# A change to a kernel

A Trainium2 kernel in raw Bass. Each change is traced through the code before it is run; then its result is given, and at the end why.

## The inputs

From the reference program:

~~~python
D_MODEL = 1024
BATCH = 1
SEQ = 256
DEPTH = 2
EPS = 1e-6
HEAD_DIM = 64
Q_BLOCK = 128
LRU_WIDTH = 512
LRU_BLOCKS = 8
LRU_BLOCK = LRU_WIDTH // LRU_BLOCKS
CONV_WIDTH = 4
LRU_C = 8.0
NSA_HEADS = 8
NSA_KV_GROUPS = 2
NSA_HPG = NSA_HEADS // NSA_KV_GROUPS
CMP_LEN = 32
CMP_STRIDE = 16
CMP_HIDDEN = 128
SLC_LEN = 64
SLC_TOPN = 8
WIN = 512
FORCE_SCORE = 1e4
DSA_HEADS = 16
DSA_KV_HEADS = 2
DSA_HPG = DSA_HEADS // DSA_KV_HEADS
IDX_HEADS = 8
IDX_DIM = 64
IDX_TOPK_MAX = 256
D_FF = -(-8 * D_MODEL // (3 * 256)) * 256
NSA_Q = NSA_HEADS * HEAD_DIM
NSA_KV = NSA_KV_GROUPS * HEAD_DIM
IN0_SIZES = (LRU_WIDTH, LRU_WIDTH, NSA_Q, NSA_KV, NSA_KV, NSA_KV, NSA_KV, NSA_KV, NSA_KV, NSA_HEADS * 3)
IN0 = sum(IN0_SIZES)
MIX0 = LRU_WIDTH + NSA_Q
IN1_SIZES = (DSA_HEADS * HEAD_DIM, DSA_KV_HEADS * HEAD_DIM, DSA_KV_HEADS * HEAD_DIM, IDX_HEADS * IDX_DIM, IDX_DIM, IDX_HEADS)
IN1 = sum(IN1_SIZES)
MIX1 = DSA_HEADS * HEAD_DIM
CTX_LEN = 256
GRID_W = 64
SGU_HEADS = 4
def setup_inputs(seed=0):
    out = dict(first_inputs(seed))
    for name, value in second_inputs(seed + 1).items():
        if name != "x":
            out[name + "_2"] = value
    return out
def setup_inputs(seed=0):
    import zlib
    import numpy as np
    out = dict(_drawn_inputs(seed))
    spreads = {}
    factors = {'l0_norm_mix': 3.662,
     'l0_norm_ffn': 3.116,
     'l0_mod_b': 3.351,
     'l0_conv_b': 5.316,
     'l0_lru_ba': 8.0,
     'l0_lru_bx': 8.0,
     'l0_cmp_pe_k': 6.521,
     'l0_cmp_w1_k': 2.673,
     'l1_norm_mix': 3.104,
     'l1_norm_ffn': 3.239,
     'l1_mod_b': 3.961,
     'ctx_2': 3.563,
     'b_ada_2': 4.067,
     'sgu_norm_2': 8.0,
     'b_sgu_2': 8.0,
     'q_lora_norm_2': 8.0,
     'kv_lora_norm_2': 8.0,
     'q_norm_2': 8.0,
     'k_norm_2': 8.0}
    for name, (base, spread) in spreads.items():
        noise = np.random.default_rng([zlib.crc32(name.encode()), seed]).standard_normal(out[name].shape)
        drawn = base * np.exp(spread * noise) if base else spread * noise
        out[name] = __import__('jax').numpy.asarray(drawn.astype(out[name].dtype))
    for name, factor in factors.items():
        out[name] = (out[name] * factor).astype(out[name].dtype)
    return out
~~~

## The kernel

This version passes the check below. Parts that the changes do not touch are left out, as marked.

~~~python
from contextlib import ExitStack
import numpy as np
import concourse.bass as bass
from concourse import mybir
F32 = mybir.dt.float32
ACT = mybir.ActivationFunctionType
ALU = mybir.AluOpType
X = mybir.AxisListType.X
P = 128
D = 1024
DC = D // P
T = 256
NT = T // P
F = 2816
FC = F // P
EPS = 1e-6
HD = 64
TAKEN = -3e38
NEG = -1e30
FLOOR = -1e20
LRU = 512
LC = LRU // P
CMP_LEN, CMP_STRIDE = 32, 16
NBLK = (T - CMP_LEN) // CMP_STRIDE + 1
TOPK = min(256, T // 4)
IDX_HEADS = 8
NE, CAP, DE = 16, 2 * T // 16, 512
GE = P // CAP
NG = NE // GE
MH, NOPE, ROPE = 4, 128, 64
QKD = NOPE + ROPE
SLOTS = 6
SLOT = 4096
C_DFTN, C_DFTD = 0, 1024
C_CMP = C_DFTD + 256
C_CAUSAL = C_CMP + NT * 256
C_IDENT = C_CAUSAL + P
C_IOTA = C_IDENT + P
C_ROPE = C_IOTA + CAP
C_END = C_ROPE + 2 * T + P
VEC_NAMES = [
# ... lines 42 to 46 left out
VEC_ROWS = {"l0_mod_b": 48, "l1_mod_b": 48, "l0_norm_mix": 8, "l0_norm_ffn": 8, "l1_norm_mix": 8,
# ... lines 48 to 50 left out
HEAD_VECS = {"q_nope": ("q_norm_2", 0, NOPE), "q_rope": ("q_norm_2", NOPE, ROPE),
             "k_nope": ("k_norm_2", 0, NOPE), "k_rope": ("k_norm_2", NOPE, ROPE)}
def ffn_pieces(layer, extra):
    out, extra = [], list(extra)
    steps = -(-F // 512)
    per = -(-len(extra) // steps)
    for s in range(steps):
        out += [("wg", layer, s), ("wu", layer, s), ("wd", layer, s)]
        out += extra[:per]
        del extra[:per]
    return out
def ada_after(extra):
    out, step = {}, -1
    for key in ffn_pieces(0, extra):
        step += key[0] == "wg"
        if key[0] == "ada":
            f = min(4 * step + 3, FC - 1)
            out[f] = out.get(f, 0) + 1
    return out
def ada(matrix, first=0, end=12):
    return [("ada", matrix, s) for s in range(first, end)]
ADA_AT = {
    "start": ada(0, 0, 4),
    "lru": ada(0, 4, 8),
    "attention0": ada(0, 8, 12) + ada(1, 0, 4),
    "ffn0": ada(1, 4, 12) + ada(2, 0, 4),
    "norm1": ada(2, 4, 5),
    "attention1": ada(2, 5, 12) + ada(3, 0, 1),
    "ffn1": ada(3, 1, 12),
}
def weight_pieces():
# ... lines 82 to 98 left out
def program(nc, A):
    ctx = ExitStack()
    with ctx:
        def sb(name, cols):
            return ctx.enter_context(nc.sbuf_tensor(name, [P, cols], F32))
        def sem(name):
            return ctx.enter_context(nc.semaphore(name))
# ... lines 106 to 117 left out
        SCR = 19456
        scr = sb("scr", SCR)
        banks = [ctx.enter_context(nc.psum_tensor(f"bank{i}", [P, 512], F32)) for i in range(8)]
        def v3(t, o, a, b):
            return t[:, o:o + a * b].rearrange("p (a b) -> p a b", a=a)
# ... lines 123 to 137 left out
        def vec(name, c=0, n=1):
            return vecs[:, vcol[name] + c:vcol[name] + c + n]
        MODO = [0, 48, 96, 192]
        def mod(matrix, seg, c, n=1, cond=0):
            if matrix < 2:
                o = MODO[matrix] + seg * 8 + c
                return mods[:, o:o + n]
            o = MODO[matrix] + (seg * 8 + c) * 2 + cond
            return mods[:, o:o + 2 * n - 1:2] if n > 1 else mods[:, o:o + 1]
        def ac(i, c=0, n=1):
            return acol[:, i * 8 + c:i * 8 + c + n]
# ... lines 149 to 153 left out
        def dmas_of(key):
            if key[0] == "out" and key[1:] == (0, 1) or key[0] == "out" and key[1] == 1:
                return 2
            if key[0] == "moe" and key[2] == 2:
                return GE
            return n_dma.get(key[0], 1)
# ... lines 160 to 163 left out
        def slot(k):
            return ring[:, (k % SLOTS) * SLOT:(k % SLOTS + 1) * SLOT]
# ... lines 166 to 170 left out
        pe_to_dve, dve_read = sem("pe_to_dve"), sem("dve_read")
        pe_to_act, act_read = sem("pe_to_act"), sem("act_read")
        pe_phase, act_phase, dve_phase = sem("pe_phase"), sem("act_phase"), sem("dve_phase")
        dve_chain, act_chain = sem("dve_chain"), sem("act_chain")
# ... lines 175 to 180 left out
        ada_rows, ada_copied = sem("ada_rows"), sem("ada_copied")
        ada_cols, ada_read = sem("ada_cols"), sem("ada_read")
        gu_ready, silu_ready, act_ready = sem("gate_up_ready"), sem("silu_ready"), sem("act_ready")
        acc_ready = sem("acc_ready")
        scores_ready, negmax_ready, exp_done = sem("scores_ready"), sem("negmax_ready"), sem("exp_done")
        probs_ready, turned, turned_copied = sem("probs_ready"), sem("turned"), sem("turned_copied")
        index_added = sem("index_added")
        xs_ready, gu_done, hid_silu, hid_ready = sem("xs_ready"), sem("gu_done"), sem("hid_silu"), sem("hid_ready")
        hid_turned, hid_copied, y_ready, y_read = sem("hid_turned"), sem("hid_copied"), sem("y_ready"), sem("y_read")
        class Arena:
            def __init__(self, at=0):
                self.at = at
            def take(self, *shape):
                n = 1
                for s in shape:
                    n *= s
                ap = scr[:, self.at:self.at + n]
                self.at += n
                assert self.at <= SCR, self.at
                if len(shape) == 2:
                    ap = ap.rearrange("p (a b) -> p a b", a=shape[0])
                elif len(shape) == 3:
                    ap = ap.rearrange("p (a b c) -> p a b c", a=shape[0], b=shape[1])
                return ap
# ... lines 205 to 301 left out
        def source(key):
            kind = key[0]
            def cols(w, o, n):
                return [((0, P), (0, DC * n), w[:, o:o + n].rearrange("(c p) n -> p c n", p=P))]
            if kind == "ada":
                m, s = key[1:]
                w = A[f"l{m}_mod_w"] if m < 2 else A["w_ada_2"][m - 2]
# ... lines 309 to 355 left out
        def moe_source(layer, kind, group, s, j):
            name = ("w_gate_2", "w_up_2", "w_down_2")[kind]
            w = A[name][layer].rearrange("(g e) (s p) n -> g e s p n", e=GE, p=P)
            if kind < 2:
                return w[group, j, 2 * s:2 * s + 2].rearrange("s p n -> p s n")
            return w[group, j, s]
        @block.sync
        def _(sp):
# ... lines 364 to 377 left out
            for n, (a, first, m) in HEAD_VECS.items():
                o = vcol[n] - 2 * P
                for copy in range(P // m):
                    sp.dma_start(vec_rows[o:o + 2, 2, copy * m:(copy + 1) * m], A[a][:, first:first + m])\
                        .then_inc(loads, 16)
            for i, n in enumerate(("l0_cmp_pe_k", "l0_cmp_pe_v")):
# ... lines 384 to 389 left out
            def load_rows(layer):
                sp.dma_start(sgu_gain, A["sgu_norm_2"][layer:layer + 1, :].to_broadcast([P, 256]))\
                    .then_inc(row_loads, 16)
                for h in range(MH):
                    lo = h % 2 * HD
                    sp.dma_start(sgu_bias[lo:lo + HD, h // 2, :],
                                 A["b_sgu_2"][layer, h:h + 1, :].to_broadcast([HD, P])).then_inc(row_loads, 16)
# ... lines 397 to 417 left out
                    if len(src.shape) == 3:
                        dst = dst.rearrange("p (a b) -> p a b", a=src.shape[1])
                    sp.dma_start(dst, src).then_inc(slot_loaded[k % SLOTS], 16)
                k += 1
                if key == ("mla", 0) \
                        and ("mla", 0) not in pieces[:k - 1]:
                    sp.wait_ge(ada_cols, 48)
                    for l in range(2):
                        sp.dma_start(v3(wrt, l * P, DC, NE),
                                     A["w_router_2"][l].rearrange("(c p) n -> p c n", p=P))\
                            .then_inc(row_loads, 16)
                    load_rows(0)
                if key == ("mla", 1) and pieces[k - 3][0] == "moe":
                    sp.wait_ge(slots_released, k - 2)
                    load_rows(1)
            sp.wait_ge(out_copied, DC // 2)
            sp.dma_start(A["out"][0].rearrange("(t p) d -> p t d", p=P), tok_in[:, :, :]).then_inc(stored, 16)
            sp.wait_ge(stored, 16)
        N_LOADS = 16 * (1 + sum(len(n) for n in VEC_NAMES) + 6 + 4 + 2 + 1)
        LAYERS = 2
        def nsa_units():
            return [(qt, c, g) for qt in range(NT) for c in range(4) for g in range(2)]
        def dsa_units():
            return [(qt, cp, g) for qt in range(NT) for cp in range(4) for g in range(2)]
        def mla_units():
            return [(qt, h) for qt in range(NT) for h in range(MH)]
        @block.tensor
        def _(pe):
            n = {"dve": 0, "act": 0, "columns_read": 0, "piece": 0, "phase": 0, "ln": 0, "unit": 0, "ada": 0, "gu": 0,
                 "squares": 0, "h": 0, "turned": 0, "from_act": 0, "from_dve": 0}
            ada_log = []
            owed = []
            def mm(out, lhsT, rhs, start=True, stop=True, signal=None):
                ins = nc.tensor.matmul(out, lhsT, rhs, start=start, stop=stop, skip_group_check=True)
                if signal is not None:
                    ins.then_inc(signal, 1)
                elif owed:
                    owed.pop(0)
                    ins.then_inc(slots_released, 1)
                return ins
            def turn(out, in_, signal=None):
                k = in_.shape[0]
                ins = nc.tensor.transpose(out, in_, ident[0:k, 0:k])
                if signal is not None:
                    ins.then_inc(signal, 1)
                return ins
            def barrier():
                n["phase"] += 1
                pe.drain().then_inc(pe_phase, 1)
                pe.wait_ge(act_phase, n["phase"])
                pe.wait_ge(dve_phase, n["phase"])
            def from_dve():
                n["from_dve"] += 1
                pe.wait_ge(dve_made_for_pe, n["from_dve"])
            def from_act():
                n["from_act"] += 1
                pe.wait_ge(act_made_for_pe, n["from_act"])
            def bank_for_dve():
                k = n["dve"]
                n["dve"] += 1
                if k >= 2:
                    pe.wait_ge(dve_read, k - 1)
                return banks[k % 2]
            def bank_for_act():
                k = n["act"]
                n["act"] += 1
                if k >= 2:
                    pe.wait_ge(act_read, k - 1)
                if n["turned"] > n["columns_read"]:
                    pe.wait_ge(ada_read, n["turned"])
                    n["columns_read"] = n["turned"]
                return banks[2 + k % 2]
            def use(key):
                k = n["piece"]
                assert pieces[k] == key, (pieces[k], key)
                n["piece"] += 1
                pe.wait_ge(slot_loaded[k % SLOTS], landed[k])
                return slot(k)
            def release():
                owed.append(1)
            def settle():
                while owed:
                    owed.pop(0)
                    pe.drain().then_inc(slots_released, 1)
            def norm(sq, modulated=True):
                b = bank_for_dve()
                for c in range(DC):
                    n["squares"] += 1
                    pe.wait_ge(squares_ready, n["squares"])
                    mm(b[:, 0:T], ones[:, :], sq[:, c, :], start=(c == 0), stop=(c == DC - 1),
                       signal=pe_to_dve if c == DC - 1 else None)
                if modulated:
                    n["h"] += 1
            def wait_h(c):
                pe.wait_ge(h_ready, (n["h"] - 1) * DC + c + 1)
            def to_T(out, w, o, m, h=hT, signal=None):
                for c in range(DC):
                    mm(out, w[:, c, o:o + m], h[:, c, :], start=(c == 0), stop=(c == DC - 1),
                       signal=signal if c == DC - 1 else None)
            def to_tok(out, w, o, m, t, h=hT, signal=None):
                for c in range(DC):
                    mm(out, h[:, c, t * P:(t + 1) * P], w[:, c, o:o + m], start=(c == 0),
                       stop=(c == DC - 1), signal=signal if c == DC - 1 else None)
            def ada_columns():
                k = n["ada"] - 1
                matrix, s = ada_log[-1]
                lo, m = (0, 1) if matrix < 2 else (1, 2)
                pe.wait_ge(ada_copied, k + 1)
                if k >= 1:
                    pe.wait_ge(ada_read, k)
                for j in range(4):
                    mm(banks[3][:, j * m:(j + 1) * m], brow[:, (k % 2) * 512 + j * P:(k % 2) * 512 + (j + 1) * P],
                       selector[:, lo:lo + m], signal=ada_cols if j == 3 else None)
            def ada_pieces(keys, turn_last=True):
                for key in keys:
                    w = use(key).rearrange("p (c n) -> p c n", c=DC)
                    k = n["ada"]
                    if k >= 1:
                        pe.wait_ge(ada_copied, k)
                    for c in range(DC):
                        j = c % 4
                        mm(banks[2][32 * j:32 * j + 32, :], csil[:, c, :], w[:, c, :], start=(c < 4),
                           stop=(c >= 4), signal=ada_rows if c == DC - 1 else None)
                    release()
                    if n["ada"] > n["turned"]:
                        ada_columns()
                        n["turned"] += 1
                    n["ada"] += 1
                    ada_log.append(key[1:])
                if turn_last and n["ada"] > n["turned"]:
                    ada_columns()
                    n["turned"] += 1
            def accumulate(out_bank0, lhs, rhs, first, last):
                for c in range(DC):
                    b = banks[out_bank0 + c // 2]
                    mm(b[:, (c % 2) * T:(c % 2 + 1) * T], lhs[:, c * P:(c + 1) * P], rhs,
                       start=first and c % 2 == 0, stop=last,
                       signal=acc_ready if last and c == DC - 1 else None)
            def mixed():
                pe.wait_ge(dve_read, n["dve"])
                pe.wait_ge(exp_done, n["unit"])
                pe.wait_ge(turned_copied, n["unit"])
            def out_proj(keys, y):
                for half, key in enumerate(keys):
                    w = use(key).rearrange("p (c n) -> p c n", c=4)
                    for k in range(4):
                        accumulate(4, w[:, k, :], y[:, half * 4 + k, :], half == 0 and k == 0,
                                   half == 1 and k == 3)
                    release()
            def ffn(layer, extra):
                keys = ffn_pieces(layer, extra)
                steps = -(-F // 512)
                def down(f, wdp, k, rel):
                    pe.wait_ge(act_ready, f_base + f + 1)
                    accumulate(4, wdp[:, k, :], actT[:, f % 4, :], f == 0, f == FC - 1)
                    if rel:
                        release()
                f_base = n["gu"]
                at = 0
                for s in range(steps):
                    nf = min(4, FC - 4 * s)
                    wg = use(("wg", layer, s))[:, 0:DC * nf * P].rearrange("p (c n) -> p c n", c=DC)
                    wu = use(("wu", layer, s))[:, 0:DC * nf * P].rearrange("p (c n) -> p c n", c=DC)
                    for k in range(nf):
                        f = 4 * s + k
                        b = banks[(f_base + f) % 2]
                        if f >= 2:
                            pe.wait_ge(act_ready, f_base + f - 1)
                        elif f == 0:
                            pe.wait_ge(dve_read, n["dve"])
                        for c in range(DC):
                            if f == 0:
                                wait_h(c)
                            mm(b[:, 0:T], wg[:, c, k * P:(k + 1) * P], hT[:, c, :], start=(c == 0),
                               stop=(c == DC - 1))
                        for c in range(DC):
                            mm(b[:, T:2 * T], wu[:, c, k * P:(k + 1) * P], hT[:, c, :],
                               start=(c == 0), stop=(c == DC - 1),
                               signal=gu_ready if c == DC - 1 else None)
                        if k > 0:
                            if k == 1:
                                wd = use(("wd", layer, s))[:, 0:nf * D].rearrange("p (c n) -> p c n", c=nf)
                            down(f - 1, wd, k - 1, False)
                    release()
                    release()
                    down(4 * s + nf - 1, wd, nf - 1, True)
                    at += 3
                    mods_ = []
                    while at < len(keys) and keys[at][0] == "ada":
                        mods_.append(keys[at])
                        at += 1
                    ada_pieces(mods_, s == steps - 1)
                n["gu"] += FC
                settle()
            def attention(N, S, V, n_blocks, pt_, pr_, fill=()):
                u0 = n["unit"]
                for i in range(N + 2):
                    if i < N:
                        u = u0 + i
                        if u >= 2:
                            pe.wait_ge(exp_done, u - 1)
                        S(i, banks[4 + u % 2])
                    if 1 <= i <= N:
                        u = u0 + i - 1
                        pe.wait_ge(probs_ready, u + 1)
                        if u >= 2:
                            pe.wait_ge(turned_copied, u - 1)
                        nb = n_blocks(i - 1)
                        for b in range(nb):
                            turn(banks[6 + u % 2][:, b * P:(b + 1) * P],
                                 pr_[:, u % 2, b * P:(b + 1) * P], turned if b == nb - 1 else None)
                    if i >= 2:
                        u = u0 + i - 2
                        pe.wait_ge(turned_copied, u + 1)
                        V(i - 2, pt_[:, u % 2, :])
                    if fill and i % 2 == 1 and i // 2 < len(fill):
                        ada_pieces([fill[i // 2]], i // 2 == len(fill) - 1)
                n["unit"] += N
            pe.wait_ge(loads, N_LOADS)
            from_dve()
            b = bank_for_dve()
            for t in range(3):
                rows = third_rows if t == 2 else sum(VEC_ROWS[m] for m in VEC_NAMES[t])
                turn(b[:, t * P:t * P + rows], vec_rows[0:rows, t, :])
            for i in range(2):
                turn(b[:, 384 + i * 32:416 + i * 32], pe_rows[:, i * P:(i + 1) * P],
                     pe_to_dve if i == 1 else None)
            for src in (tok_in, tok_in2):
                for c in range(DC):
                    b = bank_for_dve() if c % 2 == 0 else b
                    for t in range(NT):
                        turn(b[:, (c % 2) * T + t * P:(c % 2) * T + (t + 1) * P],
                             src[:, t, c * P:(c + 1) * P], pe_to_dve if c % 2 and t == 1 else None)
            from_act()
            ada_pieces(ADA_AT["start"])
            norm(hT)
            w = use(("in0", 1)).rearrange("p (c n) -> p c n", c=DC)
            for c in range(DC):
                wait_h(c)
            for m in range(LC):
                b = bank_for_dve()
                to_T(b[:, 0:T], w, m * P, P, signal=pe_to_dve)
            release()
# ... lines 661 to 746 left out
            def S(i, b):
                qt, c, g = units[i]
                nk, lo = (qt + 1) * P, g * HD
                for s, kk in enumerate((ks0, kw0)):
                    mm(b[:, s * nk:(s + 1) * nk], q0[lo:lo + HD, c, qt * P:(qt + 1) * P],
                       kk[lo:lo + HD, 0:nk], start=(s == 0), stop=False)
                for s in range(2):
                    mm(b[:, (s + 1) * nk - P:(s + 1) * nk], ident, causal, start=False, stop=True,
                       signal=scores_ready if s else None)
            def V(i, ptu):
                qt, c, g = units[i]
                lo, nb = g * HD, qt + 1
                if g == 0:
                    bank[0] = bank_for_dve()
                o = bank[0][lo:lo + HD, 0:P]
                h = 4 * g + c
                mm(o, vc[32 * c:32 * c + NBLK, g, :],
                   pcT[32 * c:32 * c + NBLK, g, qt * P:(qt + 1) * P], start=True, stop=False)
                for s, vt in enumerate((vs0, vw0)):
                    for k in range(nb):
                        last = s == 1 and k == nb - 1
                        mm(o, vt[:, k, lo:lo + HD], ptu[:, (s * nb + k) * P:(s * nb + k + 1) * P],
                           start=False, stop=last, signal=pe_to_dve if last and g else None)
            ada_pieces(ADA_AT["lru"])
            attention(len(units), S, V, lambda i: 2 * (units[i][0] + 1), pt, pr, ADA_AT["attention0"])
# ... lines 772 to 820 left out
            def S1(i, b):
                qt, cp, g = units1[i]
                nk, lo = (qt + 1) * P, g * HD
                if cp == 0 and g == 0:
                    from_dve()
                for s in range(2):
                    mm(b[:, s * nk:(s + 1) * nk], q1[lo:lo + HD, 2 * cp + s, qt * P:(qt + 1) * P],
                       k1[lo:lo + HD, 0:nk], start=(s == 0), stop=False)
                for s in range(2):
                    mm(b[:, s * nk:(s + 1) * nk], ident, sel[:, qt, 0:nk], start=False, stop=True,
                       signal=scores_ready if s else None)
            def V1(i, ptu):
                qt, cp, g = units1[i]
                nb, lo = qt + 1, g * HD
                if g == 0:
                    bank[0] = bank_for_dve()
                b = bank[0]
                for s in range(2):
                    for k in range(nb):
                        last = k == nb - 1
                        mm(b[lo:lo + HD, s * P:(s + 1) * P], v1[:, k, lo:lo + HD],
                           ptu[:, (s * nb + k) * P:(s * nb + k + 1) * P], start=(k == 0), stop=last,
                           signal=pe_to_dve if last and s and g else None)
            attention(len(units1), S1, V1, lambda i: 2 * (units1[i][0] + 1), pt1, pr1, ADA_AT["attention1"])
            mixed()
# ... lines 846 to 850 left out
            def mixers(layer, stream):
# ... lines 852 to 916 left out
                def head_sums(plain, rotated):
                    for g in range(2):
                        b = bank_for_dve()
                        for c in range(2):
                            mm(b[:, c * T:(c + 1) * T], ones[:, :], plain[:, g, c, :], start=True, stop=False)
                            mm(b[:, c * T:(c + 1) * T], ones[g * HD:(g + 1) * HD, :],
                               rotated(c)[g * HD:(g + 1) * HD, :], start=False, stop=True,
                               signal=pe_to_dve if c else None)
# ... lines 925 to 962 left out
                def S2(i, b):
                    qt, h = units2[i]
                    c, lo = h // 2, h % 2 * HD
                    mm(b[:, 0:nk], qTn[:, h, qt * P:(qt + 1) * P], kTn[:, h, 0:nk], start=True, stop=False)
                    mm(b[:, 0:nk], qTr[lo:lo + HD, c, qt * P:(qt + 1) * P], kTr[lo:lo + HD, c, 0:nk],
                       start=False, stop=True, signal=scores_ready)
                def V2(i, ptu):
                    qt, h = units2[i]
                    b = bank_for_dve()
                    nb = nk // P
                    for k in range(nb):
                        mm(b[:, 0:P], vv[:, k, h * P:(h + 1) * P], ptu[:, k * P:(k + 1) * P],
                           start=(k == 0), stop=(k == nb - 1), signal=pe_to_dve if k == nb - 1 else None)
                from_dve()
                release()
# ... lines 978 to 1022 left out
            def experts(layer, streams):
                k0 = n["piece"]
                ns = len(streams)
                assert pieces[k0][0] == "moe"
# ... lines 1027 to 1030 left out
                with pe.Fori(0, NG) as g:
                    def piece(m):
                        k = k0 + m
                        pe.wait_ge(slot_loaded[k % SLOTS], g * gain[k % SLOTS] + landed[k])
                        return slot(k)
                    pe.wait_ge(xs_ready, g + (base + 1))
                    for kind in range(2):
                        for s4 in range(4):
                            w = piece(kind * 4 + s4).rearrange("p (e s n) -> p e s n", e=GE, s=2)
                            for c2 in range(2):
                                c = 2 * s4 + c2
# ... lines 1042 to 1059 left out
                    for f in range(4):
                        w = piece(8 + f).rearrange("p (e n) -> p e n", e=GE)
                        for i, s in enumerate(streams):
                            if f == 0:
# ... lines 1064 to 1074 left out
                    pe.drain().then_inc(y_ready, 1)
                n["piece"] += per * NG
                barrier()
                for s in streams:
# ... lines 1079 to 1095 left out
        def _(act):
            n = {"act": 0, "phase": 0, "ln": 0, "chain": 0, "gu": 0, "unit": 0, "from_dve": 0,
                 "x": 0, "xn": 0, "ada": 0, "from_pe": 0}
            def barrier():
                n["phase"] += 1
                act.drain().then_inc(act_phase, 1)
                act.wait_ge(pe_phase, n["phase"])
                act.wait_ge(dve_phase, n["phase"])
            def link(ins):
                n["chain"] += 1
                ins.then_inc(act_chain, 1)
                act.wait_ge(act_chain, n["chain"])
            def job():
                k = n["act"]
                n["act"] += 1
                act.wait_ge(pe_to_act, k + 1)
                return banks[2 + k % 2]
            def from_dve():
                n["from_dve"] += 1
                act.wait_ge(dve_made_for_act, n["from_dve"])
            def norm(src, dst, xn_, B, std_, sq, chunks=True, scale=None):
                k = n["ln"]
                n["ln"] += 1
                for c in range(DC):
                    if chunks:
# ... lines 1121 to 1124 left out
                nc.scalar.activation(std_, std_, ACT.Sqrt).then_inc(std_ready, 1)
                for c in range(DC if B else 0):
                    n["xn"] += 1
                    act.wait_ge(xn_ready, n["xn"])
                    nc.scalar.activation(dst[:, c, :], xn_[:, c, :], ACT.Identity, bias=B(c),
                                         scale=scale(c) if scale else 1.0).then_inc(h_ready, 1)
            def ada_pieces(count):
                for _ in range(count):
                    k = n["ada"]
                    n["ada"] += 1
                    act.wait_ge(ada_rows, k + 1)
                    if k >= 2:
                        act.wait_ge(ada_cols, k - 1)
                    nc.scalar.copy(brow[:, (k % 2) * 512:(k % 2 + 1) * 512], banks[2][:, :])\
                        .then_inc(ada_copied, 1)
            def ffn(extra):
                at = ada_after(extra)
                for f in range(FC):
                    k = n["gu"]
                    n["gu"] += 1
                    act.wait_ge(gu_ready, k + 1)
                    if f >= 2:
                        act.wait_ge(act_ready, k - 1)
                    nc.scalar.activation(sil[:, k % 2, :], banks[k % 2][:, 0:T], ACT.Silu)\
                        .then_inc(silu_ready, 1)
                    ada_pieces(at.get(f, 0))
            def attention(N, segs, pr_, pt_, scale, nb_of, sums, negs, fill=0):
                u0 = n["unit"]
                for i in range(N + 1):
                    if i < N:
                        u = u0 + i
                        nb = nb_of(i)
                        nk = nb * P // segs
                        act.wait_ge(negmax_ready, u + 1)
                        for s in range(segs):
                            ins = nc.scalar.activation(
                                pr_[:, u % 2, s * nk:(s + 1) * nk], banks[4 + u % 2][:, s * nk:(s + 1) * nk],
                                ACT.Exp, bias=negs[:, (u % 2) * 2 + s:(u % 2) * 2 + s + 1], scale=scale,
                                accum_out=sums[:, (u % 2) * 2 + s:(u % 2) * 2 + s + 1])
                        ins.then_inc(exp_done, 1)
                    if i >= 1:
                        u = u0 + i - 1
                        nb = nb_of(i - 1)
                        act.wait_ge(turned, u + 1)
                        nc.scalar.copy(pt_[:, u % 2, 0:nb * P], banks[6 + u % 2][:, 0:nb * P])\
                            .then_inc(turned_copied, 1)
                    if i % 2 == 1 and i // 2 < fill:
                        ada_pieces(1)
                n["unit"] += N
            negs, sums = small[:, 84:88], small[:, 88:92]
            from_dve()
            for i, name in enumerate(("c", "c_2", "c_ctx_2")):
                ins = nc.scalar.activation(csil[:, :, i], vec(name, 0, 8), ACT.Silu)
            ins.then_inc(act_made_for_pe, 1)
            link(nc.scalar.activation(lam[:, 0:4], vec("l0_lru_lambda", 0, 4), ACT.Abs))
            link(nc.scalar.activation(lam[:, 4:8], lam[:, 0:4], ACT.Exp, scale=-1.0))
            nc.scalar.activation(lam[:, 8:12], lam[:, 4:8], ACT.Ln, bias=1.0).then_inc(act_made_for_dve, 1)
            ada_pieces(len(ADA_AT["start"]))
            from_dve()
            norm(xT, hT, xn, lambda c: mod(0, 0, c), std, hT, False)
            for m in range(LC):
                b = job()
                nc.scalar.activation(gg[:, m, :], b[:, 0:T], ACT.Gelu_apprx_tanh).then_inc(act_read, 1)
            for m in range(4):
                b = job()
                nc.scalar.copy(q0[:, m, :], b[:, 0:T]).then_inc(act_read, 1)
            b = job()
            nc.scalar.copy(ks0, b[:, 0:T]).then_inc(act_read, 1)
            b = job()
            nc.scalar.copy(vs0, b[:, 0:T].rearrange("p (a b) -> p a b", a=2)).then_inc(act_read, 1)
            b = job()
            nc.scalar.copy(kw0, b[:, 0:T]).then_inc(act_read, 1)
            b = job()
            nc.scalar.copy(vw0, b[:, 0:T].rearrange("p (a b) -> p a b", a=2)).then_inc(act_read, 1)
            b = job()
            nc.scalar.activation(gts.rearrange("p t h k -> p (t h k)"), b[:, 0:48], ACT.Sigmoid)\
                .then_inc(act_read, 1)
            for m in range(LC):
                b = job()
                nc.scalar.activation(rr[:, m, :], b[:, 0:T], ACT.Sigmoid, bias=vec("l0_lru_ba", m))
                nc.scalar.activation(ii[:, m, :], b[:, T:2 * T], ACT.Sigmoid, bias=vec("l0_lru_bx", m))\
                    .then_inc(act_read, 1)
            act.wait_ge(act_read, n["act"])
            for m in range(LC):
                nc.scalar.activation(aa[:, m, :], rr[:, m, :], ACT.Exp, scale=lam[:, 12 + m:13 + m])
# ... lines 1210 to 1213 left out
            for g, b in enumerate((g1, g2)):
                for kv in range(2):
                    ins = nc.scalar.activation(h1[:, kv, g, 0:NBLK], b[:, kv * 16:kv * 16 + NBLK],
                                               ACT.Gelu_apprx_tanh)
                    if kv:
                        ins.then_inc(act_read, 1)
            act.drain().then_inc(act_made_for_pe, 1)
            from_dve()
# ... lines 1222 to 1233 left out
            for m in range(1, 8, 2):
                b = job()
                nc.scalar.copy(q1[:, m, :], b[:, 0:T]).then_inc(act_read, 1)
            b = job()
            nc.scalar.copy(k1, b[:, 0:T]).then_inc(act_read, 1)
            for m in (1, 3):
                b = job()
                nc.scalar.copy(qi[:, m, :], b[:, 0:T]).then_inc(act_read, 1)
            barrier()
            for t in range(NT):
                for m in range(4):
# ... lines 1245 to 1248 left out
                    nc.scalar.activation(rel[:, k % 2, :], b[:, :], ACT.Relu, scale=HD ** -0.5)\
                        .then_inc(act_read, 1)
                    act.drain().then_inc(act_made_for_dve, 1)
            units1 = dsa_units()
# ... lines 1253 to 1257 left out
            def mixers(layer, stream):
# ... lines 1259 to 1261 left out
                def from_pe():
                    n["from_pe"] += 1
                    act.wait_ge(pe_made_for_act, n["from_pe"])
# ... lines 1265 to 1275 left out
                if full_:
                    b = job()
                    nc.scalar.activation(uT, b[:, :].rearrange("p (c t) -> p c t", c=2),
                                         ACT.Gelu_apprx_tanh).then_inc(act_read, 1)
                    b = job()
                    nc.scalar.activation(vg, b[:, :].rearrange("p (c t) -> p c t", c=2),
                                         ACT.Gelu_apprx_tanh).then_inc(act_read, 1)
                    act.wait_ge(act_read, n["act"])
                    for t in range(NT):
                        nc.scalar.activation(qsq[:, 0, t, :], vg[:, t, :], ACT.Square,
# ... lines 1286 to 1292 left out
                for t in range(NT):
                    b = job()
                    nc.scalar.copy(vv[:, 2 * stream + t, :], b[:, :]).then_inc(act_read, 1)
                if full_:
                    from_pe()
# ... lines 1298 to 1302 left out
                    nc.scalar.activation(qrsq, b, ACT.Square)
                    nc.scalar.copy(qraw, b).then_inc(act_read, 1)
                    act.drain().then_inc(act_made_for_pe, 1)
                from_dve()
# ... lines 1307 to 1316 left out
            def route(layer, stream):
# ... lines 1318 to 1322 left out
                for t in range(NT):
                    for half in range(2):
                        b = job()
                        nc.scalar.copy(xtok[:, t, half * 512:(half + 1) * 512], b[:, :]).then_inc(act_read, 1)
                act.drain().then_inc(act_made_for_pe, 1)
                from_dve()
                nc.scalar.activation(small[:, 128:128 + NT * NE], small[:, 128:128 + NT * NE], ACT.Exp)\
                    .then_inc(act_made_for_dve, 1)
                for c in range(1, DC, 2):
                    b = job()
                    nc.scalar.activation(xsT[stream][:, c, :], b[:, :], ACT.Identity, scale=ac(8, c),
                                         bias=mod(2 + layer, 3, c, 1, cond)).then_inc(act_read, 1)
                barrier()
            def experts(layer, streams):
# ... lines 1337 to 1339 left out
                with act.Fori(0, NG) as g:
                    for i, s in enumerate(streams):
                        ins = nc.scalar.copy(xs[s], xsT[s][:, :, bass.ts(g, P)])
                    ins.then_inc(xs_ready, 1)
                    act.wait_ge(gu_done, g + (base + 1))
# ... lines 1345 to 1347 left out
                    for i, s in enumerate(streams):
                        act.wait_ge(hid_turned, g * ns + (base_s + i + 1))
                        nc.scalar.copy(hidT[s], banks[2 * s][:, :].rearrange("p (a b) -> p a b", a=4))\
                            .then_inc(hid_copied, 1)
                barrier()
# ... lines 1353 to 1362 left out
        def _(dve):
            n = {"dve": 0, "phase": 0, "ln": 0, "chain": 0, "gu": 0, "unit": 0, "from_act": 0, "acc": 0,
                 "ada": 0, "index": 0, "from_pe": 0}
            def barrier():
                n["phase"] += 1
                dve.drain().then_inc(dve_phase, 1)
                dve.wait_ge(pe_phase, n["phase"])
                dve.wait_ge(act_phase, n["phase"])
            def link(ins):
                n["chain"] += 1
                ins.then_inc(dve_chain, 1)
                dve.wait_ge(dve_chain, n["chain"])
            def job():
                k = n["dve"]
                n["dve"] += 1
                dve.wait_ge(pe_to_dve, k + 1)
                return banks[k % 2]
            def from_act():
                n["from_act"] += 1
                dve.wait_ge(act_made_for_dve, n["from_act"])
            tt, ts_, stt = nc.vector.tensor_tensor, nc.vector.tensor_scalar, nc.vector.scalar_tensor_tensor
            def bc(ap, axis, shape):
                return ap.unsqueeze(axis).to_broadcast(shape)
            def norm(src, dst, xn_, std_, A_=None):
                k = n["ln"]
                n["ln"] += 1
                b = job()
                ts_(std_, b[:, 0:T], 1.0 / D, EPS, ALU.mult, ALU.add).then_inc(var_ready, 1)
                dve.wait_ge(std_ready, k + 1)
                nc.vector.reciprocal(std_, std_).then_inc(dve_read, 1)
                dve.wait_ge(dve_read, n["dve"])
                for c in range(DC):
                    if A_ is None:
                        ins = tt(xn_[:, c, :], src[:, c, :], std_, ALU.mult)
                    else:
                        ins = stt(xn_[:, c, :], src[:, c, :], A_(c), std_, ALU.mult, ALU.mult)
                    if dst is not None:
                        ins.then_inc(xn_ready, 1)
            def residual(dst, gate, normed=True):
                n["acc"] += 1
                dve.wait_ge(acc_ready, n["acc"])
                for c in range(DC):
                    ins = stt(dst[:, c, :], banks[4 + c // 2][:, (c % 2) * T:(c % 2 + 1) * T], gate(c),
                              dst[:, c, :], ALU.mult, ALU.add)
                    if normed:
                        ins.then_inc(x_ready, 1)
            def ada_pieces(keys):
                for _, matrix, s in keys:
                    n["ada"] += 1
                    dve.wait_ge(ada_cols, n["ada"])
                    if matrix < 2:
                        src, dst = banks[3][:, 0:4], mods[:, MODO[matrix] + 4 * s:MODO[matrix] + 4 * s + 4]
                        bias = vec(f"l{matrix}_mod_b", 4 * s, 4)
                    else:
                        src = banks[3][:, 0:8].rearrange("p (a b) -> p a b", b=2)
                        o = MODO[matrix] + 8 * s
                        dst = mods[:, o:o + 8].rearrange("p (a b) -> p a b", b=2)
                        bias = bc(vec("b_ada_2", (matrix - 2) * 48 + 4 * s, 4), 2, [P, 4, 2])
                    tt(dst, src, bias, ALU.add).then_inc(ada_read, 1)
                dve.wait_ge(ada_read, n["ada"])
            def scale_cols(i, matrix, seg, cond=0, gain=None):
                s = mod(matrix, seg, 0, 8, cond)
                if gain is None:
                    return ts_(ac(i, 0, 8), s, 1.0, None, ALU.add)
                return stt(ac(i, 0, 8), s, 1.0, vec(gain, 0, 8), ALU.add, ALU.mult)
            def ffn(extra):
                at, done = ada_after(extra), 0
                for f in range(FC):
                    k = n["gu"]
                    n["gu"] += 1
                    dve.wait_ge(silu_ready, k + 1)
                    tt(actT[:, f % 4, :], sil[:, k % 2, :], banks[k % 2][:, T:2 * T], ALU.mult)\
                        .then_inc(act_ready, 1)
                    if f in at:
                        upto = done + at[f]
                        end = upto if f == FC - 1 else upto - 1
                        ada_pieces(extra[n_ada[0]:end])
                        n_ada[0] = end
                        done = upto
                n_ada[0] = 0
            n_ada = [0]
            def attention(N, segs, pr_, scale, nb_of, sums, negs, gate, V, every, fill=()):
                u0 = n["unit"]
                rs = small[:, 94:98]
                for i in range(N + 2):
                    if i < N:
                        u = u0 + i
                        nk = nb_of(i) * P // segs
                        dve.wait_ge(scores_ready, u + 1)
                        ng = negs[:, (u % 2) * 2:(u % 2) * 2 + segs]
                        link(nc.vector.tensor_reduce(
                            ng, banks[4 + u % 2][:, 0:segs * nk].rearrange("p (s k) -> p s k", s=segs),
                            X, ALU.max))
                        ts_(ng, ng, FLOOR, -scale, ALU.max, ALU.mult).then_inc(negmax_ready, 1)
                    if 1 <= i <= N:
                        u = u0 + i - 1
                        nk = nb_of(i - 1) * P // segs
                        dve.wait_ge(exp_done, u + 1)
                        sm = sums[:, (u % 2) * 2:(u % 2) * 2 + segs]
                        r = rs[:, (u % 2) * 2:(u % 2) * 2 + segs]
                        link(ts_(r, sm, 1e-30, None, ALU.max))
                        link(nc.vector.reciprocal(r, r))
                        if gate is not None:
                            link(tt(r, r, gate(i - 1), ALU.mult))
                        for s in range(segs):
                            p_ = pr_[:, u % 2, s * nk:(s + 1) * nk]
                            ins = ts_(p_, p_, r[:, s:s + 1], None, ALU.mult)
                        ins.then_inc(probs_ready, 1)
                    if i >= 2 and (i - 2) % every == every - 1:
                        b = job()
                        V(i - 2, b)
                    if fill and i % 2 == 1 and 1 <= i // 2 < len(fill):
                        ada_pieces([fill[i // 2 - 1]])
                        if i // 2 == len(fill) - 1:
                            ada_pieces([fill[-1]])
                n["unit"] += N
            negs, sums = small[:, 84:88], small[:, 88:92]
            nc.vector.memset(csil_[:, :], 0.0)
            nc.vector.memset(ones[:, :], 1.0).then_inc(dve_made_for_pe, 1)
            dve.wait_ge(loads, N_LOADS)
            nc.vector.tensor_reduce(selector[:, 0:3], ident.rearrange("p (j i) -> p i j", j=4)[:, 0:3, :],
                                    X, ALU.add)
            b = job()
            for t in range(3):
                rows = third_rows if t == 2 else sum(VEC_ROWS[m] for m in VEC_NAMES[t])
                nc.vector.tensor_copy(vecs[:, t * P:t * P + rows], b[:, t * P:t * P + rows])
            nc.vector.tensor_copy(peT, b[:, 384:448]).then_inc(dve_read, 1)
            dve.drain().then_inc(dve_made_for_act, 1)
            for dst in (xT, cT):
                for c in range(0, DC, 2):
                    b = job()
                    nc.vector.tensor_copy(dst[:, c:c + 2, :], b[:, :].rearrange("p (a b) -> p a b", a=2))\
                        .then_inc(dve_read, 1)
            from_act()
            link(ts_(lam[:, 12:16], vec("l0_lru_lambda", 0, 4), -1.0, 0.0, ALU.mult, ALU.max))
            e_, l_, s_ = lam[:, 4:8], lam[:, 8:12], lam[:, 12:16]
            w1, w2, w3 = small[:, 100:104], small[:, 104:108], small[:, 108:112]
            link(ts_(w1, e_, 1.0, None, ALU.add))
            link(ts_(w1, w1, 1.0, None, ALU.subtract))
# ... lines 1502 to 1582 left out
            def V0(i, b):
                qt, c, g = units[i]
                nc.vector.tensor_copy(yT[:, 4 + c, qt * P:(qt + 1) * P], b[:, 0:P]).then_inc(dve_read, 1)
            def gate0(i):
                qt, c, g = units[i]
                return gts[:, qt, 4 * g + c, 1:3]
# ... lines 1589 to 1641 left out
            def V1(i, b):
                qt, cp, g = units1[i]
                nc.vector.tensor_copy(yT[:, 2 * cp:2 * cp + 2, qt * P:(qt + 1) * P],
                                      b[:, 0:2 * P].rearrange("p (s t) -> p s t", s=2)).then_inc(dve_read, 1)
# ... lines 1646 to 1769 left out
                def V2(i, b):
                    qt, h = units2[i]
                    nc.vector.tensor_copy(yT[:, 4 + h, qt * P:(qt + 1) * P], b[:, 0:P]).then_inc(dve_read, 1)
# ... lines 1773 to 1861 left out
INS = ["x", "c", "l0_norm_mix", "l0_norm_ffn", "l0_mod_w", "l0_mod_b", "l0_w_in", "l0_conv_w",
# ... lines 1863 to 1869 left out
def shape_tables():
# ... lines 1871 to 1884 left out
    for t in range(NT):
        seen = (blk[None, :] * CMP_STRIDE + CMP_LEN - 1 <= (t * P + q)[:, None]) & (blk[None, :] < NBLK)
        tab[:, C_CMP + t * 256:C_CMP + (t + 1) * 256] = np.tile(np.where(seen, 0.0, NEG), (1, 8))
# ... lines 1888 to 1900 left out
def kernel(**inputs):
# ... lines 1902 to 1905 left out
    for name in INS:
        a = np.ascontiguousarray(inputs[name])
        arrays[f"in_{name}"] = a
        aps[name] = nc.dram_tensor(f"in_{name}", a.shape, mybir.dt.from_np(a.dtype), kind="ExternalInput").ap()
    table = shape_tables()
    arrays["shape_tables"] = table
    aps["shape_tables"] = nc.dram_tensor("shape_tables", table.shape, F32, kind="ExternalInput").ap()
    aps["out"] = nc.dram_tensor("out", (1, T, D), F32, kind="ExternalOutput").ap()
# ... lines 1914 to 1917 left out
~~~

## The check

Each version is built for the chip and then run in the instruction-level simulator with its race detector on. The run must end, and the outputs must be finite and agree with the reference within bounds. A version can fail by a data race, a semaphore race, a deadlock, NaN or inf, wrong values, a read of memory that it has not written, or a refusal by the build. The simulator fills memory that was never written with NaN and refuses most reads of bytes that still belong to an earlier tile.

## Change 1, to the kernel above

~~~diff
--- before.py
+++ after.py
@@ -552,7 +552,7 @@
                     b = banks[out_bank0 + c // 2]
                     mm(b[:, (c % 2) * T:(c % 2 + 1) * T], lhs[:, c * P:(c + 1) * P], rhs,
                        start=first and c % 2 == 0, stop=last,
-                       signal=acc_ready if last and c == DC - 1 else None)
+                       signal=acc_ready if last and c % 2 else None)
             def mixed():
                 pe.wait_ge(dve_read, n["dve"])
                 pe.wait_ge(exp_done, n["unit"])
@@ -611,25 +611,25 @@
                 settle()
             def attention(N, S, V, n_blocks, pt_, pr_, fill=()):
                 u0 = n["unit"]
-                for i in range(N + 2):
+                for i in range(N + 3):
                     if i < N:
                         u = u0 + i
                         if u >= 2:
                             pe.wait_ge(exp_done, u - 1)
                         S(i, banks[4 + u % 2])
-                    if 1 <= i <= N:
-                        u = u0 + i - 1
+                    if 2 <= i < N + 2:
+                        u = u0 + i - 2
                         pe.wait_ge(probs_ready, u + 1)
                         if u >= 2:
                             pe.wait_ge(turned_copied, u - 1)
-                        nb = n_blocks(i - 1)
+                        nb = n_blocks(i - 2)
                         for b in range(nb):
                             turn(banks[6 + u % 2][:, b * P:(b + 1) * P],
                                  pr_[:, u % 2, b * P:(b + 1) * P], turned if b == nb - 1 else None)
-                    if i >= 2:
-                        u = u0 + i - 2
+                    if i >= 3:
+                        u = u0 + i - 3
                         pe.wait_ge(turned_copied, u + 1)
-                        V(i - 2, pt_[:, u % 2, :])
+                        V(i - 3, pt_[:, u % 2, :])
                     if fill and i % 2 == 1 and i // 2 < len(fill):
                         ada_pieces([fill[i // 2]], i // 2 == len(fill) - 1)
                 n["unit"] += N
@@ -1150,7 +1150,13 @@
                     ada_pieces(at.get(f, 0))
             def attention(N, segs, pr_, pt_, scale, nb_of, sums, negs, fill=0):
                 u0 = n["unit"]
-                for i in range(N + 1):
+                for i in range(N + 2):
+                    if i >= 2:
+                        u = u0 + i - 2
+                        nb = nb_of(i - 2)
+                        act.wait_ge(turned, u + 1)
+                        nc.scalar.copy(pt_[:, u % 2, 0:nb * P], banks[6 + u % 2][:, 0:nb * P])\
+                            .then_inc(turned_copied, 1)
                     if i < N:
                         u = u0 + i
                         nb = nb_of(i)
@@ -1162,12 +1168,6 @@
                                 ACT.Exp, bias=negs[:, (u % 2) * 2 + s:(u % 2) * 2 + s + 1], scale=scale,
                                 accum_out=sums[:, (u % 2) * 2 + s:(u % 2) * 2 + s + 1])
                         ins.then_inc(exp_done, 1)
-                    if i >= 1:
-                        u = u0 + i - 1
-                        nb = nb_of(i - 1)
-                        act.wait_ge(turned, u + 1)
-                        nc.scalar.copy(pt_[:, u % 2, 0:nb * P], banks[6 + u % 2][:, 0:nb * P])\
-                            .then_inc(turned_copied, 1)
                     if i % 2 == 1 and i // 2 < fill:
                         ada_pieces(1)
                 n["unit"] += N
@@ -1399,9 +1399,10 @@
                     if dst is not None:
                         ins.then_inc(xn_ready, 1)
             def residual(dst, gate, normed=True):
-                n["acc"] += 1
-                dve.wait_ge(acc_ready, n["acc"])
                 for c in range(DC):
+                    if c % 2 == 0:
+                        n["acc"] += 1
+                        dve.wait_ge(acc_ready, n["acc"])
                     ins = stt(dst[:, c, :], banks[4 + c // 2][:, (c % 2) * T:(c % 2 + 1) * T], gate(c),
                               dst[:, c, :], ALU.mult, ALU.add)
                     if normed:
@@ -1444,7 +1445,7 @@
             def attention(N, segs, pr_, scale, nb_of, sums, negs, gate, V, every, fill=()):
                 u0 = n["unit"]
                 rs = small[:, 94:98]
-                for i in range(N + 2):
+                for i in range(N + 3):
                     if i < N:
                         u = u0 + i
                         nk = nb_of(i) * P // segs
@@ -1468,9 +1469,9 @@
                             p_ = pr_[:, u % 2, s * nk:(s + 1) * nk]
                             ins = ts_(p_, p_, r[:, s:s + 1], None, ALU.mult)
                         ins.then_inc(probs_ready, 1)
-                    if i >= 2 and (i - 2) % every == every - 1:
+                    if i >= 3 and (i - 3) % every == every - 1:
                         b = job()
-                        V(i - 2, b)
+                        V(i - 3, b)
                     if fill and i % 2 == 1 and 1 <= i // 2 < len(fill):
                         ada_pieces([fill[i // 2 - 1]])
                         if i // 2 == len(fill) - 1:
~~~

### Trace

1. The hunks in order.
- PE `accumulate`: `acc_ready` is now raised at each odd `c` of the last pass, so 4 raises for PSUM banks 4..7 instead of 1.
- PE `attention`: the loop runs N+3 trips. In trip i it issues S(i), turns unit i-2 (banks 6/7, `pr_`), and issues V(i-3) (`pt_`, banks 0/1).
- ACT `attention`: N+2 trips. The copy of unit i-2 (banks 6/7 to `pt_`) now stands before the exp of unit i (`pr_`, `sums`).
- DVE `residual`: `n["acc"]` and its wait advance once per bank.
- DVE `attention`: N+3 trips, with V(i-3) in place of V(i-2).

2. `acc_ready` counts. The last pass gives c=1 (bank 4), c=3 (bank 5), c=5 (bank 6), c=7 (bank 7). `residual` waits at c=0, 2, 4, 6 with `n["acc"]` rising by one, so the first call waits for 1, 2, 3, 4 and the second for 5..8. The counts match for each accumulate/residual pair. Raises or waits on `acc_ready` inside the omitted lines cannot be checked.

3. Can DVE read a bank that PE still writes? The raise for bank 4 sits on the c=1 matmul of the last pass, after c=0 of that pass and all earlier passes. The Trainium skill's PSUM page says matmuls start and complete in program order and that an increment attached to the matmul fires on completion. PE then touches only banks 5..7, so bank 4 is final and free. The same holds for the other banks. There is no collision.

4. Effect on `owed`. In `mm` a signalled matmul does not pop `owed`. On the last ffn step two releases are owed before `down(..., last)`: c=0 pops one, c=1 signals, c=2 pops the other. Before the change c=1 popped it. `settle()` drains whatever is still owed. Slot release is one matmul later and never lost.

5. What may now be overwritten while the last six matmuls run? After the first raise DVE writes `dst[:, 0, :]` and raises `x_ready`, and ACT's `norm` may then square chunk 0 into `sq`. PE is still reading the accumulate's rhs (`yT` or `actT`) and its weight slot. DVE's `xn_` and `std_` writes come after `job()`, hence after PE's norm matmuls, so they are safe. The printed norm call uses `hT` for `sq`. The gate/up reads of `hT` precede the final `down` in PE order and are complete. Whether some later norm passes a `sq` that overlaps `yT` or `actT` is in omitted lines; no printed line shows such an overlap. The suspicion stays as residual risk.

6. Attention, first trips, u0=0.
- Trip 0: PE issues S(0) to bank 4. DVE reduces and raises negmax 1. ACT exps unit 0 and `exp_done` is 1.
- Trip 1: S(1) to bank 5, negmax 2, exp 1. DVE normalises unit 0 and `probs_ready` is 1.
- Trip 2: S(2) waits `exp_done>=1`, which holds. The turn of unit 0 waits `probs_ready>=1` and writes bank 6. ACT copies unit 0, then exps unit 2 once DVE has raised negmax 3.
- Trip 3: S(3), turn(1) to bank 7, then V(0) waits `turned_copied>=1`. DVE at i=3 with `every`=1 takes V(0); with `every`=2 it takes V(1) at i=4.

No wait points to a later trip of another engine.

7. Is `pr_` (two halves) overwritten too early? Exp(i) writes half i%2, last read by turn(i-2). ACT in trip i first does `act.wait_ge(turned, u + 1)` with u=i-2, so that turn is complete. This is why the copy moved ahead of the exp. For i=0,1 of a later attention, ACT's final trips N and N+1 already waited for every earlier turn.

8. `pt_`. Copy(i-2) writes the half last read by V(i-4). PE issues V(i-4) in trip i-1 and turn(i-2) in trip i; matmuls complete in order, and ACT waits on that turn's signal. Closed.

9. Banks 6/7. Turn(u) waits `turned_copied>=u-1`, meaning copy(u-2) is done. Banks 4/5: S(i) waits `exp_done>=i-1`, meaning exp(i-2) is done, and that exp waited for the DVE reduce of the same bank. Both close.

10. `negs` and `sums`. DVE writes `negs` for unit i after `scores_ready` i+1, which follows `exp_done` i-1, so exp(i-2) has read them. Exp(i) overwrites `sums` of unit i-2. DVE's linked read precedes `probs_ready` of i-2, which precedes turn(i-2), on which ACT waited. Closed.

11. V banks. NSA's `bank[0]` is taken at g=0, now in odd trips, and finished at g=1 in the next even trip. The ada work of an odd trip now falls between the two halves. It writes banks 2 and 3 only, and calls no `bank_for_dve`. The halves sit on partitions 0..63 and 64..127, which are different quadrants, so their `start` flags do not clear each other. For MLA, PE trip u+3 waits for DVE to have read V(u-2) in its trip u+1, whose needs are S(u+1), exp(u) and PE's V(u-2), all earlier PE work.

12. Ada fills, length 8 (attention0: 4+4, attention1: 7+1), N=16. Middle trip i=7:
- PE issues S(7), turn(5), V(4), the rows of fill[3] and the columns of fill[2]. Those columns need `ada_copied` of fill[2], given by ACT in trip 5, and `ada_read` of fill[1], given by DVE in trip 5.
- ACT does copy(5), exp(7), then the rows of fill[3].
- DVE does negmax(7), probs(6), then fill[2].

Last filled trip i=15: PE also issues the columns of fill[7] and waits for ACT's copy after exp(15). That exp needs negmax(15), which DVE raises at the start of trip 15. DVE's preceding trip 14 needs V(11), issued by PE in trip 14. DVE then takes fill[6] and fill[7]. No cycle forms. Trips 17 and 18 have i//2 of 8 or 9, so no extra piece runs.

13. The tail, N=16. PE trip 16 turns 14 and runs V(13). Trip 17 turns 15 and runs V(14). Trip 18 runs V(15). ACT copies unit 15 in trip 17. DVE takes V(15) at i=18, since (18-3)%2 is 1. With MLA's N=8, PE and DVE end at trip 10 with V(7) and ACT ends at trip 9 with copy(7). Every unit occurs exactly once. `mixed()` still waits for all `dve_read`, `exp_done` and `turned_copied`, so `yT` and banks 4..7 are ready for `out_proj`.

14. S1 calls `from_dve()` at units 0 and 8. DVE's attention loop prints no raise of `dve_made_for_pe`, and V1 has none. The raises lie in omitted code; the order of S trips on PE is unchanged, and DVE reaches the reduce of unit 7 without needing S(8). Nothing printed makes that wait later than its producer.

15. Weighing. The pipeline deepening is consistent on three engines, and the bank-wise `acc_ready` is balanced. Inside attention, exp(i) over `pr_` is closed by the ACT wait on `turned` that precedes it. The early DVE read in `residual` is closed by in-order matmul completion and the per-bank raise. What remains is the unseen `sq` overlap of step 5 and any hidden user of `acc_ready`. The forecast is a pass.

Verdict before the run: it passes the check (chance of passing: 80 in 100).

### Result

The version failed with a data race.

~~~text
PsumBankConflict: PSUM bank conflict (core 0): Activation READ(bank2) and the earlier PE WRITE(bank2) both use PSUM bank 2, partitions 0-31, and nothing orders them: the earlier instruction is PE instruction #1804 and engine Activation is only synchronized with PE instructions through #1793.
Prior Instruction I-2879 :  PE Matmult wait:S[ada_copied]>=29 out=[dt.float32@bank2_set:[[512, 32], [1, 512]]] in=[dt.float32@ring_set+4096:[[24576, 128], [1, 512]], dt.float32@csil_set:[[256, 128], [1, 32]]] start_tensor_calc=True stop_tensor_calc=False tile_size=(128, 32) tile_position=(0, 0) 
Current Instruction I-6639 : ACT Activation wait:S[index_added]>=10 out=[dt.float32@scr_set+7696:[[19456, 128], [1, 512]]] in=[dt.float32@bank2_set:[[512, 128], [1, 512]], 0, 0.125, 0] func=ActivationFunctionType.Relu  update:S[act_read]++1
~~~

## Trying a fix

The PE matmul #1804 waits for `ada_copied` 29. Pieces before `attention1` number 4+4+8+12+1=29, so it is `fill[0]`, c=0, writing bank 2 in trip 1. The ACT instruction is an index `Relu` reading bank 2; its `index_added` 10 likely places it in t=1. That `ada_copied` count includes no copy later than the Relus, and `ada_pieces` never waits on `act_read`. Before the change, trip 1 first turned unit 0; its `probs_ready` followed exp 0, which ACT issues after every Relu. `if 2 <= i < N + 2:` moved that turn to trip 2, leaving `fill[0]` behind S1, whose `from_dve()` likely covers only the first query tile. A repair must order the first fill after all ACT bank reads. Waiting there for `act_read` does so without moving turns or fills. Later fills follow copies issued after the Relus.

~~~diff
--- before.py
+++ after.py
@@ -632,4 +632,6 @@
                         V(i - 3, pt_[:, u % 2, :])
                     if fill and i % 2 == 1 and i // 2 < len(fill):
+                        if i == 1:
+                            pe.wait_ge(act_read, n["act"])
                         ada_pieces([fill[i // 2]], i // 2 == len(fill) - 1)
                 n["unit"] += N
~~~

`n["act"]` counts every bank handed to ACT, and each printed job raises `act_read` once, so the wait ends after the last Relu has read its bank. The old turn of unit 0 already implied as much, so no cycle should arise. The columns in bank 3 follow a copy that ACT issues after the Relus. The remaining risks are a left-out job with another count and a later overlap under the earlier `residual`; both weigh less than the closed order. Chance of passing: 82 in 100.

The patched version passed the check.

The run confirms that waiting for `act_read` before `fill[0]` closes the reported conflict and that the wait ends; the patched version was not run on a chip. It cures the fault and keeps the change whole; the same line also stands before the first fill of the NSA attention. The rows of a first fill go to bank 2, so only the ACT reads of that bank had to come first, not all ACT bank reads; the wait takes in those of bank 3 as well. The query tile behind `from_dve()` and the Relu's token tile remain guesses at left-out lines.

## Why change 1 failed

The Trainium skill's PSUM page forbids two engines in one bank and quadrant at once, so the code must order them. `bank_for_act` waits only for the job two back, which leaves up to two banks unread; before the change, the `probs_ready` wait in trip 1 covered them. On a chip, an overlap gives a collision error and wrong reads, and a write that arrives first overwrites unread scores.

The trace in hindsight. Step 12 stopped short. Its finding of no cycle stands, but it tested the fills only for that, at i=7 and i=15, and did not run i=1, where the first piece is issued. Step 11 noted that the ada work "writes banks 2 and 3 only" but did not ask who still reads bank 2. Step 6 left the fill out, so the wait that vanished ahead of the piece went unseen.

The printed lines were enough to raise the suspicion: PE's `ada_pieces` waits only on `slot_loaded` and `ada_copied` before it writes bank 2, while the `Relu` of the ACT index loop signals its read with `.then_inc(act_read, 1)`. Step 14 looked at `from_dve()` for deadlock alone; its call once per `qt` hints that the first call need not cover the second token tile's index work.

Step 15 was false where it called the pipeline deepening consistent on three engines and left only the `sq` overlap and a hidden user of `acc_ready` as remaining risks: the fill piece's write to bank 2 was still open, and the forecast of a pass rested on that list. The `acc_ready` change was not involved, and the patched version keeps it.

To carry over. When a software pipeline is deepened by a trip, list the waits that leave each early trip, and check the side work still issued there (here a fill piece in a shared PSUM bank) against the readers left over from the preceding phase.
